# A change to a kernel

A Trainium2 kernel in Tile. Each change is traced through the code before it is run; then its result is given, and at the end why.

## The inputs

From the reference program:

~~~python
D_MODEL = 1024
BATCH = 1
SEQ = 128
DEPTH = 2
DEC_BATCH = 1
DEC_SEQ = 256
PAST_LEN = 128
GRID_W = 64
HEAD_DIM = 64
D_MIX = D_MODEL
GROUP_W = D_MIX // 4
H_A = GROUP_W // HEAD_DIM
H_B = GROUP_W // HEAD_DIM
KV_B = H_B // 2
H_C = GROUP_W // HEAD_DIM
KV_C = H_C // 2
D_HY = GROUP_W
HY_ORDER = 2
HY_IN = (HY_ORDER + 1) * D_HY
SHORT_CONV = 3
FILTER_EMB = 33
FILTER_FW = 64
HY_FAST_DECAY = 0.3
HY_SLOW_DECAY = 1.5
HY_TARGET = 0.01
D_FF = 256 * ((8 * D_MODEL // 3 + 255) // 256)
N_MOD = 9
MLSTM_CHUNK = 64
Q_BLOCK = 128
WINDOW = 128
ROPE_BASE = 10000.0
EPS = 1e-6
IN_SIZES = (GROUP_W, GROUP_W, GROUP_W, GROUP_W, 2 * H_A, 2 * H_A,
            GROUP_W, KV_B * HEAD_DIM, KV_B * HEAD_DIM,
            GROUP_W, KV_C * HEAD_DIM, KV_C * HEAD_DIM,
            HY_IN)
N_IN = sum(IN_SIZES)
F32 = jnp.float32
kernel_name = 'hybrid_diffusion_trunk_step'
_first_inputs = setup_inputs
_narrow_inputs = setup_inputs
~~~

The reference program's inputs, by name, type and shape:

~~~text
x_prompt: float32 [1, 128, 1024]
x_sample: float32 [1, 256, 1024]
state_mlstm_C: float32 [1, 2, 2, 4, 64, 64]
state_mlstm_n: float32 [1, 2, 2, 4, 64]
state_mlstm_m: float32 [1, 2, 2, 4]
cache_gattn_k: float32 [1, 2, 128, 2, 64]
cache_gattn_v: float32 [1, 2, 128, 2, 64]
cache_swa_k: float32 [1, 2, 128, 2, 64]
cache_swa_v: float32 [1, 2, 128, 2, 64]
c: float32 [1, 1024]
c_ctx: float32 [1024]
w_ada: float32 [2, 1024, 9216]
b_ada: float32 [2, 9216]
g_ff1: float32 [2, 1024]
w1_gate: float32 [2, 1024, 2816]
w1_up: float32 [2, 1024, 2816]
w1_down: float32 [2, 2816, 1024]
g_mix: float32 [2, 1024]
w_in: float32 [2, 1024, 2832]
b_gates: float32 [2, 16]
g_mlstm: float32 [2, 256]
g_qnorm: float32 [2, 64]
g_knorm: float32 [2, 64]
sinks: float32 [2, 4]
conv_w: float32 [2, 3, 768]
conv_b: float32 [2, 768]
filt_w1: float32 [2, 33, 64]
filt_b1: float32 [2, 64]
filt_w2: float32 [2, 64, 64]
filt_b2: float32 [2, 64]
filt_w3: float32 [2, 64, 256]
filt_b3: float32 [2, 256]
filt_freq: float32 [2, 64]
hyena_bias: float32 [2, 256]
w_out: float32 [2, 1024, 1024]
g_ff2: float32 [2, 1024]
w2_gate: float32 [2, 1024, 2816]
w2_up: float32 [2, 1024, 2816]
w2_down: float32 [2, 2816, 1024]
g_final: float32 [1024]
~~~

## The kernel

This version passes the check below. Parts that the changes do not touch are left out, as marked.

~~~python
import math
from contextlib import ExitStack
import numpy as np
import concourse.bass as bass
import concourse.tile as tile
from concourse import mybir
from concourse._compat import with_exitstack
F32 = mybir.dt.float32
F32R = mybir.dt.float32r
BF16 = mybir.dt.bfloat16
I32 = mybir.dt.int32
AF = mybir.ActivationFunctionType
ALU = mybir.AluOpType
AX = mybir.AxisListType
P = 128
DM = 1024
KD = DM // P
NP_, NS = 128, 256
NT = NP_ + NS
DEPTH = 2
# ... lines 21 to 23 left out
HD = 64
EPS = 1e-6
NEG = -1.0e30
CW = 256
KC = 4
WCH = KC * CW
# ... lines 30 to 32 left out
C_AQ, C_AK, C_AV, C_AO, C_AI, C_BQ, C_BK, C_CQ, C_CK, C_DU = 0, 256, 512, 768, 1024, 1040, 1296, 1552, 1808, 2064
# ... lines 34 to 83 left out
def trunk_kernel(ctx: ExitStack, tc: tile.TileContext, I: dict, C: dict, O: list):
    nc = tc.nc
    V, S, G, T = nc.vector, nc.scalar, nc.gpsimd, nc.tensor
    const = ctx.enter_context(tc.tile_pool(name="const", bufs=1))
    xp = ctx.enter_context(tc.tile_pool(name="xp", bufs=1))
    wst = ctx.enter_context(tc.tile_pool(name="wst", bufs=4))
    whi = ctx.enter_context(tc.tile_pool(name="whi", bufs=4))
    wlo = ctx.enter_context(tc.tile_pool(name="wlo", bufs=4))
# ... lines 92 to 96 left out
    def mm(name):
        return pmm.tile([P, 512], F32, tag="mm", name=name)
    def small(name):
        return psm.tile([P, 512], F32, tag="sm", name=name)
    def bc(ap, shape):
        return ap.to_broadcast(shape)
# ... lines 103 to 126 left out
    def col(name, i=0, n=1):
        g, r = rows[name]
        return ctile[g][:, r + i:r + i + n]
# ... lines 130 to 135 left out
    ident = cload("ident", [P, P], C["ident"], eng=nc.scalar)
# ... lines 137 to 155 left out
    def residual_in(acc, sqs):
        cols_c()
        S.activation(out=sc[:, :, 0], in_=col("c_ctx", 0, 8), func=AF.Silu)
        S.activation(out=sc[:, :, 1], in_=col("c", 0, 8), func=AF.Silu)
        for b in range(3):
            tb = slice(b * P, (b + 1) * P)
# ... lines 162 to 177 left out
        V.tensor_scalar(out=yi, in0=ai, scalar1=1, scalar2=None, op0=ALU.logical_shift_right)
        V.tensor_scalar(out=yi, in0=yi, scalar1=-1.0, scalar2=float(0x5F3759DF), op0=ALU.mult, op1=ALU.add)
        for _ in range(3):
# ... lines 181 to 184 left out
    def weights(src, nk, ncol, name, paired=False):
        return weights_split(weights_load(src, nk, ncol, name, paired), nk, ncol, name)
    def weights_load(src, nk, ncol, name, paired=False):
        n = nk * ncol
        st = wst.tile([P, WCH], F32, tag="wst", name="st_" + name)
        out = st[:, :n].rearrange("p (k f) -> p k f", k=nk)
        if paired:
            for kv in range(2):
                nc.sync.dma_start(out=out[kv * 64:kv * 64 + 64], in_=src.rearrange("(kv g d) f -> kv d g f", kv=2, g=2)[kv])
        else:
            nc.sync.dma_start(out=out, in_=src.rearrange("(k p) f -> p k f", p=P))
        return st
    split_ins = []
    def weights_split(st, nk, ncol, name):
        n = nk * ncol
        hi = whi.tile([P, WCH], F32R, tag="whi", name="hi_" + name)
        lo = wlo.tile([P, WCH], F32R, tag="wlo", name="lo_" + name)
# ... lines 202 to 204 left out
    def prod3(out, lh, ll, rh, rl, start, stop):
        T.matmul(out, lhsT=lh, rhs=rh, start=start, stop=False)
        T.matmul(out, lhsT=lh, rhs=rl, start=False, stop=False)
        T.matmul(out, lhsT=ll, rhs=rh, start=False, stop=stop)
    def split(src, hi, lo):
        S.copy(hi, src)
        V.tensor_tensor(out=lo, in0=src, in1=hi.bitcast(F32), op=ALU.subtract)
# ... lines 212 to 219 left out
        V.tensor_tensor(out=mp, in0=sums.rearrange("p (k s) -> p k s", s=2), in1=bc(badd[:, l, kt:kt + n].unsqueeze(2), [P, n, 2]), op=ALU.add)
        V.tensor_tensor(out=mp, in0=mp, in1=bc(bmul[:, l, kt:kt + n].unsqueeze(2), [P, n, 2]), op=ALU.mult)
# ... lines 222 to 230 left out
    def ada_reduce_now(acc, l, kt, n):
        pm = sm.tile([P, 6], F32, tag="adasum", bufs=2, name="adasum")
        for s in range(2):
            pt = small(f"ada{l}_{kt}")
# ... lines 235 to 239 left out
    def ada_reduce(acc, l, kt, n):
# ... lines 241 to 249 left out
        pt = small(f"ada{l}_{kt}")
# ... lines 251 to 267 left out
    def stager(pair):
        turn = [0]
# ... lines 270 to 275 left out
    class Filler:
        late = []
        def __init__(self, units, stage):
            self.units, self.stage, self.run, self.credit = list(units), stage, [], 0.0
# ... lines 280 to 309 left out
    class Norm:
        def __init__(self, name, l=0, sh=0, scl=0, early=True, pair=0):
            self.name, self.l, self.sh, self.scl, self.early, self.pair = name, l, sh, scl, early, pair
            self.acc = sm.tile([P, NT], F32, tag="sqacc", bufs=1, name="acc" + name)
# ... lines 314 to 333 left out
        def rms_sum(self):
            st = small("st" + self.name)
            for b in range(3):
                tb = slice(b * P, (b + 1) * P)
# ... lines 338 to 362 left out
        def apply_k(self, k):
            t = sm.tile([P, NT], F32, tag="nt", bufs=3, name="nt")
            for s, (t0, n) in enumerate(STREAMS):
                tb, shift = slice(t0, t0 + n), mcol(self.l, self.sh, s, k)
# ... lines 367 to 377 left out
        for s, (t0, n) in enumerate(STREAMS):
# ... lines 379 to 386 left out
    def ffn(l, wg, wu, wd, gate, name, nm, nxt, units, mid=None, last=None, pre=None):
        with pre["pools"] if pre else ExitStack() as pools:
            ht = pre["ht"] if pre else pools.enter_context(tc.tile_pool(name="ht" + name, bufs=2, reuse_waits="tile"))
            ah, al = [], []
            def hid_tiles(i, f0, f1):
                hid = pools.enter_context(tc.tile_pool(name=f"hid{i}{name}", bufs=1, reuse_waits="tile"))
                for f in range(f0, f1):
                    for q, ts in (("h", ah), ("l", al)):
                        ts.append(hid.tile([P, NT], F32R, name=f"a{q}{f}"))
# ... lines 396 to 399 left out
            rd = 8.0 * len(units[1]) / 24 * 1.03
# ... lines 401 to 415 left out
            for j in range(KF // 2):
                early = j == 0
                first = early and pre
# ... lines 419 to 561 left out
        V.tensor_tensor(out=s1, in0=sA, in1=sB, op=ALU.add)
# ... lines 563 to 565 left out
        V.tensor_scalar(out=arg, in0=a1, scalar1=frc, scalar2=None, op0=ALU.mult)
# ... lines 567 to 579 left out
        V.tensor_scalar(out=s2, in0=ps2[:, :NT], scalar1=col("filt_b2"), scalar2=None, op0=ALU.add)
        V.tensor_scalar(out=arg2, in0=s2, scalar1=fr, scalar2=None, op0=ALU.mult)
# ... lines 582 to 604 left out
    def mixer_constants():
        K = {}
        wmask32 = sm.tile([P, 2 * P], F32, tag="nt", bufs=3, name="wmask32")
        nc.gpsimd.dma_start(out=wmask32, in_=C["wmask"])
        K["wmask"] = const.tile([P, 2 * P], BF16, name="wmask")
        tc.keep_in_program_order(S.copy(K["wmask"], wmask32))
        K["ident16"] = const.tile([P, P], BF16, name="ident16")
        tc.keep_in_program_order(S.copy(K["ident16"], ident))
        for nm_, ap, shape in (("gq", I["g_qnorm"], [P, DEPTH, HD]), ("gk", I["g_knorm"], [P, DEPTH, HD]),
                               ("sinks", I["sinks"], [P, DEPTH, 4])):
            K[nm_] = const.tile(shape, F32, name=nm_)
            nc.gpsimd.dma_start(out=K[nm_], in_=ap.partition_broadcast(P))
        tc.keep_in_program_order(V.tensor_scalar(out=K["gq"], in0=K["gq"], scalar1=0.125, scalar2=None, op0=ALU.mult))
        for nm_ in ("bi", "bf", "m0r"):
            K[nm_] = const.tile([GR, DEPTH], F32, name=nm_)
# ... lines 620 to 625 left out
    GR = GB + 4
    def mixer(l, K, nm, nxt, fill):
        win_l = I["w_in"][l]
        mxs = ExitStack()
        mx = mxs.enter_context(tc.tile_pool(name=f"mx{l}", bufs=1, reuse_waits="tile"))
        am = mxs.enter_context(tc.tile_pool(name=f"at{l}", bufs=1, reuse_waits="tile"))
        mes = ExitStack()
        ml = mes.enter_context(tc.tile_pool(name=f"ml{l}", bufs=1, reuse_waits="tile"))
# ... lines 634 to 638 left out
        def tok_major(ps, c0, name):
            for kc in range(0, KD, 2):
# ... lines 641 to 643 left out
                for b in range(3):
                    tb = slice(b * P, (b + 1) * P)
# ... lines 646 to 666 left out
        for i, c0 in enumerate((C_AQ, C_AK)):
# ... lines 668 to 681 left out
        hh, hl = nm.hh, nm.hl
        ch, cl = (wide(2 * nm.pair + i)[:, :, :NT] for i in range(2))
# ... lines 684 to 695 left out
        G.tensor_copy(out=gpad.rearrange("p (k g f) -> p k g f", k=KD, g=4)[:, :, :, 0:4], in_=gw.rearrange("p k (g f) -> p k g f", g=4))
        gwh, gwl = weights_split(gpad, KD, P, f"gates{l}")
        pg = small("gates")
        for k in range(KD):
            prod3(pg[:, :NT], gwh[:, k, :], gwl[:, k, :], hh[k], hl[k], k == 0, k == KD - 1)
# ... lines 701 to 703 left out
        fg, la, Br, ar, Mr = (grow(t) for t in ("E", "E", "nb", "ga", "nb"))
        S.copy(fg, pg[64:64 + GR, :NT])
        V.tensor_scalar(out=fg, in0=fg, scalar1=K["bf"][:, l:l + 1], scalar2=None, op0=ALU.add)
        V.scalar_tensor_tensor(out=la, in0=fg, scalar=-1.0, in1=fg, op0=ALU.mult, op1=ALU.min)
        S.activation(out=la, in_=la, func=AF.Exp)
        S.activation(out=la, in_=la, func=AF.Ln, bias=1.0)
        V.scalar_tensor_tensor(out=fg, in0=fg, scalar=0.0, in1=la, op0=ALU.min, op1=ALU.subtract)
        def scan(o, i, inits, **ops):
            for r in (slice(0, GB), slice(GB, GR)):
                for (t0, n), init in zip(STREAMS, inits):
                    f = lambda t: t[r, t0:t0 + n] if r.start == 0 else t[r, t0:t0 + n][:, ::-1]
                    one = lambda: bc(ones[r, 0:1], [r.stop - r.start, n])
                    V.tensor_tensor_scan(out=f(o), data0=f(i) if o is Mr else one(), data1=f(i), initial=init if isinstance(init, float) else init[r], **ops)
        scan(Br, fg, (0.0, 0.0), op0=ALU.mult, op1=ALU.add)
        V.scalar_tensor_tensor(out=ar, in0=pg[0:GR, :NT], scalar=K["bi"][:, l:l + 1], in1=Br, op0=ALU.add, op1=ALU.subtract)
        scan(Mr, ar, (0.0, K["m0r"][:, l:l + 1]), op0=ALU.max, op1=ALU.max)
# ... lines 720 to 722 left out
        mt, wr = grow("E"), grow("E")
        V.tensor_tensor(out=mt, in0=Mr, in1=Br, op=ALU.add)
# ... lines 725 to 727 left out
        S.activation(out=em, in_=mt, func=AF.Exp, scale=-1.0)
        S.activation(out=wr, in_=Mr, func=AF.Exp, scale=-1.0, bias=K["m0r"][:, l:l + 1])
        pr = small("prow")
        for i, t in enumerate((ar, em, wr)):
            for b in range(3):
                T.transpose(pr[:, (3 * i + b) * GR:(3 * i + b + 1) * GR], t[:, b * P:(b + 1) * P], ident[:GR, :GR])
        gt = mx.tile([P, 3, 3, 8], F32, name="gt")
        prv = pr[:, 0:9 * GR].rearrange("p (i b g) -> p i b g", i=3, b=3)
        for d in range(2):
            for i in range(3):
                S.copy(gt[:, i, :, d * 4:d * 4 + 4], prv[:, i, :, d * GB:d * GB + 4])
        at, emt, wi = gt[:, 0], gt[:, 1], gt[:, 2, 1:3]
        pvo = [mm(f"pvo{b}") for b in range(3)]
# ... lines 741 to 743 left out
        G.memset(va[:, :, :, HD:HD + 1], 1.0)
        for b in range(3):
            S.copy(va[:, b, :, 0:HD], pvo[b][:, 0:256].rearrange("p (h d) -> p h d", h=4))
        for b in range(3):
            S.activation(out=so[:, b, :], in_=pvo[b][:, 256:512], func=AF.Sigmoid)
        V.tensor_tensor(out=so, in0=so, in1=bc(gsml.unsqueeze(1), [P, 3, 256]), op=ALU.mult)
        Cn = ml.tile([P, 2, 2, 2, HD + 1], F32, name="Cn")
        G.memset(Cn, 0.0)
        for d in range(2):
            for par in range(2):
                r = slice(par * 64, par * 64 + 64)
                nc.gpsimd.dma_start(out=Cn[r, :, d, par, 0:HD], in_=I["state_mlstm_C"][0, l, d].rearrange("(hh par) d e -> par d hh e", par=2)[par])
                nc.gpsimd.dma_start(out=Cn[r, :, d, par, HD:HD + 1],
                                    in_=I["state_mlstm_n"][0, l, d].rearrange("(hh par) (d o) -> par d hh o", par=2, o=1)[par],
                                    allow_slow_non_contiguous=True)
        scP = ml.tile([P, 4, P], F32, name="scP")
        for par in range(2):
            pP = small("pP")
            r = slice(par * 64, par * 64 + 64)
            for c in range(2):
                T.matmul(pP[:, c * P:(c + 1) * P], lhsT=qk[r, 2 + c, 0:NP_], rhs=qk[r, c, 0:NP_], start=True, stop=True)
            S.copy(scP[:, par::2, :], pP[:, 0:256].rearrange("p (h t) -> p h t", h=2))
        kS = ml.tile([P, 4, HD], F32, tag="kS", name="kS")
        pk = small("pk")
        for m in range(2):
            T.transpose(pk[:, m * P:(m + 1) * P], qk[:, 2 + m, 0:NP_], ident)
        S.copy(kS, pk[:, 0:256].rearrange("p (h d) -> p h d", h=4))
        kw = ml.tile([P, 2, 4, HD], F32, name="kw")
        hs = ml.tile([P, 3, 256], F32, name="hs")
        inter = [sm.tile([P, 2, 3 * P], F32, tag="adacc", bufs=2, name="inter").rearrange("p a c -> p (a c)")[:, :8 * (HD + 1)]
                 .rearrange("p (d h e) -> p d h e", d=2, h=4) for _ in range(2)]
        for b in range(2):
            for c in range(2):
                pI = small("pI")
                T.matmul(pI[:, :4 * (HD + 1)], lhsT=qk[:, c, (b + 1) * P:(b + 2) * P], rhs=Cn[:, c].rearrange("p d h e -> p (d h e)"), start=True, stop=True)
                V.tensor_tensor(out=inter[b][:, :, 2 * c:2 * c + 2, :], in0=pI[:, :4 * (HD + 1)].rearrange("p (d h e) -> p d h e", d=2, h=2),
                                in1=bc(wi[:, b, :].rearrange("p (d h) -> p d h", d=2)[:, :, 2 * c:2 * c + 2].unsqueeze(3), [P, 2, 2, HD + 1]), op=ALU.mult)
        pSs = {}
        for h in range(4):
            c = h // 2
            if h % 2 == 0:
                for hh_ in (h, h + 1):
                    pSs[hh_] = small("pS")
                for s in range(2):
                    for hh_ in (h, h + 1):
                        r = slice((hh_ % 2) * 64, (hh_ % 2) * 64 + 64)
# ... lines 790 to 793 left out
            for d in range(2):
# ... lines 795 to 797 left out
                E = ml.tile([P, 512], F32, tag="E", bufs=2, name="E")
# ... lines 799 to 801 left out
                def diff(o, i, bias, mask):
                    V.scalar_tensor_tensor(out=o, in0=i, scalar=bias, in1=mask, op0=ALU.subtract, op1=ALU.add)
                two = lambda ap: ap.rearrange("p (b t) -> p b t", b=2)
                diff(E[:, 0:128], nb[:, 0:NP_], a(0), md)
                if d == 0:
                    diff(two(E[:, 128:384]), tsw, a(1), two(cmask[:, 0:256]))
                    diff(E[:, 384:512], nb[:, 256:384], a(2), md)
                else:
                    diff(E[:, 128:256], nb[:, 128:256], a(1), md)
                    diff(two(E[:, 256:512]), tsw, a(2), two(cmask[:, 256:512]))
                S.activation(out=E, in_=E, func=AF.Exp, scale=-1.0)
                V.tensor_scalar(out=kw[:, d, h, :], in0=kS[:, h, :], scalar1=E[:, 127:128] if d == 0 else E[:, 0:1], scalar2=None, op0=ALU.mult)
                V.tensor_tensor(out=E[:, 0:128], in0=scP[:, h, :], in1=E[:, 0:128], op=ALU.mult)
                V.tensor_tensor(out=E[:, 128:512], in0=pS[:, d * 128:d * 128 + 384], in1=E[:, 128:512], op=ALU.mult)
                po = small("poq")
                terms = (((0, 0),), ((1, 256),), ((1, 128), (2, 384))) if d == 0 else (((0, 0),), ((1, 128), (2, 384)), ((2, 256),))
                for b in range(3):
                    for i, (sb, off) in enumerate(terms[b]):
                        T.matmul(po[:, b * 65:(b + 1) * 65], lhsT=E[:, off:off + P], rhs=va[:, sb, h, :], start=(i == 0), stop=(i == len(terms[b]) - 1))
                num = ml.tile([P, 3, HD + 1], F32, tag="num", bufs=2, name="num")
                S.copy(num[:, 0, :], po[:, 0:65])
                for b in range(1, 3):
                    V.tensor_tensor(out=num[:, b, :], in0=po[:, b * 65:(b + 1) * 65], in1=inter[b - 1][:, d, h, :], op=ALU.add)
                den = ml.tile([P, 3], F32, tag="den", bufs=2, name="den")
                V.tensor_tensor(out=den, in0=num[:, :, HD], in1=emt[:, :, g], op=ALU.max)
                V.scalar_tensor_tensor(out=den, in0=num[:, :, HD], scalar=-1.0, in1=den, op0=ALU.mult, op1=ALU.max)
                V.reciprocal(out=den, in_=den)
                hv = hs[:, :, h * HD:(h + 1) * HD]
                if d == 0:
                    V.tensor_tensor(out=hv, in0=num[:, :, 0:HD], in1=bc(den.unsqueeze(2), [P, 3, HD]), op=ALU.mult)
                else:
                    V.tensor_tensor(out=num[:, :, 0:HD], in0=num[:, :, 0:HD], in1=bc(den.unsqueeze(2), [P, 3, HD]), op=ALU.mult)
                    V.tensor_tensor(out=hv, in0=hv, in1=num[:, :, 0:HD], op=ALU.add)
        rh = head_rstd(lambda b: hs[:, b, :], 4, "mh")
        V.tensor_tensor(out=so, in0=so, in1=hs, op=ALU.mult)
        V.tensor_tensor(out=hs.rearrange("p b (h d) -> p (b h) d", h=4), in0=so.rearrange("p b (h d) -> p (b h) d", h=4),
                        in1=bc(rh.rearrange("p b h -> p (b h)").unsqueeze(2), [P, 12, HD]), op=ALU.mult)
        to_cat(hs, 0)
        for d in range(2):
            pc = small("pc")
            for h in range(4):
                T.matmul(pc[:HD, h * 65:(h + 1) * 65], lhsT=kw[:, d, h, :], rhs=va[:, 0, h, :], start=True, stop=True)
            cs = ml.tile([HD, 4, HD + 1], F32, tag="cs" if d == 0 else "kS", name="cs")
            S.copy(cs, pc[:HD, 0:260].rearrange("p (h e) -> p h e", h=4))
            nc.scalar.dma_start(out=O[2][0, l, d].rearrange("h d e -> d h e"), in_=cs[:, :, 0:HD])
            nc.scalar.dma_start(out=O[3][0, l, d].rearrange("h (d o) -> d h o", o=1), in_=cs[:, :, HD:HD + 1], allow_slow_non_contiguous=True)
        QW = 2 * NT
        PAIRS = [(b, g) for b in (1, 2, 0) for g in range(2)]
        class Group:
            def __init__(self, grp):
                self.isB = isB = grp == "B"
                pa = [mm(f"pa{b}") for b in range(3)]
                tok_major(pa, C_BQ if isB else C_CQ, f"{grp}{l}")
                self.kc = am.tile([P, 2 * HD], F32, tag="kc" + grp, name="kc")
                self.vc = am.tile([P, 2, HD], F32, tag="vc" + grp, name="vc")
                ksrc, vsrc = (I["cache_gattn_k"], I["cache_gattn_v"]) if isB else (I["cache_swa_k"], I["cache_swa_v"])
                nc.gpsimd.dma_start(out=self.kc, in_=ksrc[0, l].rearrange("t h d -> t (h d)"))
                nc.gpsimd.dma_start(out=self.vc, in_=vsrc[0, l])
                raw = [am.tile([P, 384], F32, tag="raw", bufs=3, name="raw") for b in range(3)]
                self.vt = vt = am.tile([P, 3, 2, HD], F32, tag="vt" + grp, name="vt")
                for b in range(3):
                    S.copy(raw[b], pa[b][:, 0:384])
                    S.copy(vt[:, b], pa[b][:, 384:512].rearrange("p (h d) -> p h d", h=2))
                ko, vo = (5, 6) if isB else (7, 8)
                nc.scalar.dma_start(out=O[vo][0, l], in_=vt[:, 0])
                self.qT = am.tile([P, QW + 4 * P], F32, tag="qT" + grp, name="qT")
                rr = head_rstd(lambda b: raw[b], 6, "qn") if isB else None
                self.blocks = {}
                for b in (1, 2, 0):
                    hat = am.tile([P, 6, HD], F32, tag="hat", bufs=3, name="hat")
                    qv = hat[:, 0:4, :].rearrange("p (g kv) d -> p kv g d", g=2)
                    rq = raw[b][:, 0:256].rearrange("p (kv g d) -> p kv g d", kv=2, g=2)
                    rk = raw[b][:, 256:384].rearrange("p (h d) -> p h d", h=2)
                    kh = hat[:, 4:6, :]
                    if b == 0:
                        kh = am.tile([P, 2, HD], F32, tag="ko", name="ko") if isB else rk
                    if isB:
                        rn = raw[b].rearrange("p (h d) -> p h d", h=6)
                        V.tensor_tensor(out=rn, in0=rn, in1=bc(rr[:, b, :].unsqueeze(2), [P, 6, HD]), op=ALU.mult)
                        V.tensor_tensor(out=qv, in0=rq, in1=bc(K["gq"][:, l:l + 1, :].unsqueeze(1), [P, 2, 2, HD]), op=ALU.mult)
                        V.tensor_tensor(out=kh, in0=rk, in1=bc(K["gk"][:, l:l + 1, :], [P, 2, HD]), op=ALU.mult)
                    else:
                        S.mul(qv, rq, 0.125)
                        if b:
                            S.copy(kh, rk)
                    if b == 0:
                        nc.gpsimd.dma_start(out=O[ko][0, l], in_=kh)
                    else:
                        cosb = rope[:, b - 1, 0:1, :]
                        sinb = rope[:, b - 1, 1, :].rearrange("p (a h f) -> p a h f", a=2, h=2)
# ... lines 892 to 901 stand in the diff
                for j, src in enumerate(self.blocks[b]):
                    T.transpose(p[:, j * P:(j + 1) * P], src.rearrange("p h d -> p (h d)"), ident)
                S.copy(self.qT[:, :3 * NT].rearrange("p (j t) -> p j t", j=3)[:, :, b * P:(b + 1) * P], p[:, :NT].rearrange("p (j t) -> p j t", j=3))
            def cached(self):
# ... lines 906 to 960 stand in the diff
        hy = hes.enter_context(tc.tile_pool(name=f"hy{l}", bufs=1, reuse_waits="tile"))
        dftf = load_dft(hy)
        dfti128 = cload("dfti128", [96, 256], C["dfti128"], hy)
        dfti256 = hy.tile([P, 2, 512], F32, name="dfti256")
        nc.gpsimd.dma_start(out=dfti256[:, 0, :], in_=C["dfti256"][0:P, :])
# ... lines 966 to 1007 stand in the diff
            for si, L, blks, nft in HPARTS:
# ... lines 1009 to 1014 stand in the diff
                    pb = hy.tile([P, 2, P], F32, tag="hb", name="hb")
                    V.tensor_tensor(out=pa[:fn], in0=X, in1=H[:fn], op=ALU.mult)
                    V.tensor_tensor(out=pb[:fn], in0=X, in1=H[:fn, ::-1, :], op=ALU.mult)
                    Y = hy.tile([P, 2, P], F32, tag=f"Y{si}_{f0}", name="Y")
                    V.tensor_tensor(out=Y[:fn, 0, :], in0=pa[:fn, 0, :], in1=pa[:fn, 1, :], op=ALU.subtract)
                    V.tensor_tensor(out=Y[:fn, 1, :], in0=pb[:fn, 0, :], in1=pb[:fn, 1, :], op=ALU.add)
                    yt[si, f0] = Y
                    yield
            py = bank("py")
            for si, L, t0, parts in ((0, 128, 0, ((0, 96, dfti128),)), (1, 256, 128, ((0, 128, dfti256[:, 0, :]), (128, 64, dfti256[:, 1, :])))):
                seq = [(f0, fn, D, ri) for f0, fn, D in parts for ri in range(2)]
# ... lines 1026 to 1078 stand in the diff
                p = [mm(f"pwo{m}") for m in range(4)]
                for i, k0 in enumerate((0, 2, 4, 6)):
                    w_src = I["w_out"][l][k0 * P:(k0 + 2) * P, q * 512:(q + 1) * 512]
                    w = weights(w_src, 2, 512, f"wo{l}{q}{k0}", paired=k0 in (2, 4))
                    for m in range(4):
                        for k in range(2):
                            prod3(p[m][:, :NT], w[0][:, k, m * P:(m + 1) * P], w[1][:, k, m * P:(m + 1) * P], ch[:, k0 + k, :], cl[:, k0 + k, :],
                                  i == 0 and k == 0, i == 3 and k == 1)
                        if i < 3:
                            next(last, None)
                for m in range(4):
                    resid(4 * q + m, p[m], l, 5)
                    nxt.prep(4 * q + m)
        hes.close()
        mxs.close()
    def units(l, k0, k1):
        return [(l, k, min(3, k1 - k)) for k in range(k0, k1, 3)]
    n0 = Norm("a0", 0, 0, 1)
    p0 = {"g": [mm(f"pg{m}") for m in range(2)], "u": [mm(f"pu{m}") for m in range(2)]}
    p0["pools"] = ExitStack()
    p0["ht"] = p0["pools"].enter_context(tc.tile_pool(name="hta0", bufs=2, reuse_waits="tile"))
    p0["shift"] = sm.tile([P, 2, 2, 2], F32, tag="shift", bufs=1, name="shift")
    K = {}
    def start(sp):
        w0, wa = {}, {}
        def load_ada(part, cc):
            wa[part, cc] = sp.tile([P, KD, CW], F32, tag="w", name="wst0")
            ada_load(wa[part, cc], 0, part * KD + 2 * cc, 2)
        rows_ = {}
        def ada_pe(part, cc):
            for _ in ada_pe_halves(part, cc):
                pass
        def ada_pe_halves(part, cc):
            pr = small("adar")
            for k in range(KD):
                if k == KD // 2:
                    yield
                T.matmul(pr[:2, :CW], lhsT=sc[:, k, :], rhs=wa[part, cc][:, k, :], start=(k == 0), stop=(k == KD - 1))
            rows_[part, cc] = sp.tile([2, CW], F32, tag="adarow", bufs=2, name="adarow")
            S.copy(rows_[part, cc], pr[:2, :CW])
            yield
        def ada_pe_finish(part, cc):
            pm = small("adat")
            for m in range(2):
                T.transpose(pm[:, 2 * m:2 * m + 2], rows_[part, cc][:, m * P:(m + 1) * P], ident[:2, :2])
            ada_finish(0, part * KD + 2 * cc, 2, pm[:, :4])
        def gained(k0, k1):
            for k in range(k0, k1):
                n0.gained(k)
        def applied(cc):
            ks = (2 * cc, 2 * cc + 1)
            ts = [sm.tile([P, NT], F32, tag="nt", bufs=3, name="nt") for _ in ks]
            for k, t in zip(ks, ts):
                for s, (t0, n) in enumerate(STREAMS):
                    tb = slice(t0, t0 + n)
                    V.scalar_tensor_tensor(out=t[:, tb], in0=x[k][:, tb], scalar=mcol(0, n0.scl, s, k), in1=n0.r[:, tb], op0=ALU.mult, op1=ALU.mult)
            for k, t in zip(ks, ts):
                for s, (t0, n) in enumerate(STREAMS):
                    S.activation(out=n0.hh[k][:, t0:t0 + n], in_=t[:, t0:t0 + n], func=AF.Identity, bias=mcol(0, n0.sh, s, k))
            for k, t in zip(ks, ts):
                for s, (t0, n) in enumerate(STREAMS):
                    tb = slice(t0, t0 + n)
                    V.scalar_tensor_tensor(out=n0.hl[k][:, tb], in0=t[:, tb], scalar=mcol(0, n0.sh, s, k), in1=n0.hh[k][:, tb].bitcast(F32), op0=ALU.add, op1=ALU.subtract)
        def join(m):
            p0.setdefault("sums", {})[m] = early_sums(p0["ht"], p0, m, n0.r)
        def products(cc, half=None):
            for k in (2 * cc, 2 * cc + 1) if half is None else (2 * cc + half,):
                for m in range(2):
                    for q in "gu":
                        w = w0[q, k // KC]
                        prod3(p0[q][m][:, :NT], w[0][:, k % KC, m * P:(m + 1) * P], w[1][:, k % KC, m * P:(m + 1) * P],
                              n0.xh[:, k, :NT], n0.xl[:, k, :NT], k == 0, k == KD - 1)
        def load_w(kc):
            for q in "gu":
                w0[q, kc] = weights_load(I["w1_gate" if q == "g" else "w1_up"][0][kc * KC * P:(kc + 1) * KC * P, 0:CW], KC, CW, f"pre{q}{kc}")
        def load_next():
            return {q: weights_load(I["w1_gate" if q == "g" else "w1_up"][0][0:KC * P, CW:2 * CW], KC, CW, f"pre1{q}") for q in "gu"}
        def split_next(st):
            p0["ahead"] = {(1, 0): {q: weights_split(st[q], KC, CW, f"pre1{q}") for q in "gu"}}
        def split_w(kc):
            for q in "gu":
                w0[q, kc] = weights_split(w0[q, kc], KC, CW, f"pre{q}{kc}")
        def ada_dve(part, cc):
            acc = ada_acc()
            for k in range(KD):
                ada_product(acc, wa[part, cc], 2, k)
                yield
            ada_reduce_now(acc, 0, part * KD + 2 * cc, 2)
            yield
        def shift_rows():
            sh = sp.tile([P, KD, 34], F32, tag="sh", bufs=1, name="sh")
            shr = sp.tile([P, KD, 34], F32R, tag="shr", bufs=1, name="shr")
            G.memset(sh, 0.0)
            fold = sp.tile([34, 2], F32, tag="fold", bufs=1, name="fold")
            G.memset(fold, 0.0)
            S.copy(fold[0:2, :], ident[0:2, 0:2])
            S.copy(fold[32:34, :], ident[32:34, 32:34])
            yield
            pr = small("shrow")
            b = mod[:, 0, 0:KD, :]
            S.copy(shr[:, :, 0:2], b)
            V.tensor_tensor(out=sh[:, :, 32:34], in0=b, in1=shr[:, :, 0:2].bitcast(F32), op=ALU.subtract)
            S.copy(shr[:, :, 2:34], sh[:, :, 2:34])
            for kc in range(0, KD, KC):
                for i, q in enumerate("gu"):
                    for k in range(kc, kc + KC):
                        w = w0[q, k // KC]
                        for n, h in ((34, 0), (2, 1)) if k < KD - 1 else ((2, 1), (34, 0)):
                            T.matmul(pr[:n, i * CW:(i + 1) * CW], lhsT=shr[:, k, 0:n], rhs=w[h][:, k % KC, :], start=(i == 0 and k == 0 and h == 0), stop=(i == 1 and k == KD - 1 and h == 0))
                if kc == 0:
                    yield
            row = sp.tile([34, 2 * CW], F32, tag="shrow", bufs=1, name="shrow")
            S.copy(row, pr[:34, :])
            pm = small("shcol")
            for i in range(4):
                T.matmul(pm[:, 2 * i:2 * i + 2], lhsT=row[:, i * P:(i + 1) * P], rhs=fold, start=True, stop=True)
            S.copy(p0["shift"], pm[:, 0:8].rearrange("p (q m s) -> p q m s", q=2, m=2))
            yield
# ... lines 1197 to 1209 left out
        next(shift)
        def steps(g, n):
            for _ in range(n):
                next(g)
# ... lines 1214 to 1216 left out
        next(a11)
        ada_pe_finish(1, 0)
        st = n0.rms_sum()
        gained(0, 2)
        next(a11)
        r = n0.rms_root(st)
# ... lines 1223 to 1227 left out
        products(0)
        ada_pe_finish(1, 2)
        steps(a00, 1)
        gained(4, 6)
        ada_pe(1, 3)
        steps(a00, 1)
        ada_pe_finish(1, 3)
        products(1)
        steps(a00, 1)
        gained(6, 7)
        steps(a00, 1)
        gained(7, 8)
        steps(a00, 4)
        ada_pe(0, 2)
        steps(a01, 2)
        next(a00)
        ada_pe_finish(0, 2)
        products(2)
        steps(a01, 2)
        n0.rbcast(r)
        steps(a01, 4)
        ada_pe(0, 3)
        next(a01)
        ada_pe_finish(0, 3)
        products(3, 0)
        next(shift)
        products(3, 1)
        applied(0)
        split_next(next_w)
        next(shift)
# ... lines 1258 to 1262 left out
    cols_m = columns("m", [("conv_w", I["conv_w"].rearrange("l j (k p) -> (l j k) p", p=P), 36, nc.gpsimd),
                           ("conv_b", row128(I["conv_b"]), 12, nc.gpsimd), ("hy_b", row128(I["hyena_bias"]), 4, nc.gpsimd),
                           ("g_mix", row128(I["g_mix"]), 16, nc.gpsimd), ("g_ff2", row128(I["g_ff2"]), 16, nc.gpsimd)])
    with tc.tile_pool(name="start", bufs=6, reuse_waits="tile") as sp, tc.manual_schedule():
# ... lines 1267 to 1269 left out
    next(filters)
    def between(j, half):
# ... lines 1272 to 1295 left out
    for l in range(DEPTH):
        nx = Norm(f"m{l}", l, 3, 4, pair=nm.pair)
        ffn(l, I["w1_gate"], I["w1_up"], I["w1_down"], 2, f"a{l}", nm, nx, plan["a", l], between if l == 0 else None, pre=p0 if l == 0 else None)
        nm, nx = nx, Norm(f"b{l}", l, 6, 7, pair=1 - nx.pair)
        mixer(l, K, nm, nx, Filler(plan["m", l], small_stage))
        nm = nx
        nx = Norm("a1", 1, 0, 1, pair=nm.pair) if l == 0 else Norm("fin", early=False, pair=nm.pair)
# ... lines 1303 to 1324 left out
def kernel(**inputs):
# ... lines 1326 to 1337 left out
    for i, shape in enumerate(_OUTS):
        outs.append(nc.dram_tensor(f"out_{i}_dram", shape, F32, kind="ExternalOutput").ap())
# ... lines 1340 to 1343 left out
~~~

## The check

Each version is built for the chip and then run in the instruction-level simulator with its race detector on. The run must end, and the outputs must be finite and agree with the reference within bounds. A version can fail by a data race, a semaphore race, a deadlock, NaN or inf, wrong values, a read of memory that it has not written, or a refusal by the build. The simulator fills memory that was never written with NaN and refuses most reads of bytes that still belong to an earlier tile. Tile gives a tile its slot at its first write; tiles of one tag take their slots in the order in which the code first writes them, while other ready work may be reordered; a deadlock over slots is found when the kernel is built.

## Change 1, to the kernel above

~~~diff
--- before.py
+++ after.py
@@ -892,10 +892,11 @@
                         t = am.tile([P, 6, HD], F32, tag="rt", bufs=2, name="rt")
                         hv = hat.rearrange("p n (a h f) -> p n a h f", a=2, h=2)
                         tv = t.rearrange("p n (a h f) -> p n a h f", a=2, h=2)
+                        E = V if isB else G
                         for hf in range(2):
-                            V.tensor_tensor(out=tv[:, :, :, hf, :], in0=hv[:, :, :, 1 - hf, :], in1=bc(sinb[:, :, hf, :].unsqueeze(1), [P, 6, 2, 16]), op=ALU.mult)
-                        V.tensor_tensor(out=hat, in0=hat, in1=bc(cosb, [P, 6, HD]), op=ALU.mult)
-                        V.tensor_tensor(out=hat, in0=hat, in1=t, op=ALU.add)
+                            E.tensor_tensor(out=tv[:, :, :, hf, :], in0=hv[:, :, :, 1 - hf, :], in1=bc(sinb[:, :, hf, :].unsqueeze(1), [P, 6, 2, 16]), op=ALU.mult)
+                        E.tensor_tensor(out=hat, in0=hat, in1=bc(cosb, [P, 6, HD]), op=ALU.mult)
+                        E.tensor_tensor(out=hat, in0=hat, in1=t, op=ALU.add)
                     self.blocks[b] = [hat[:, 0:2, :], hat[:, 2:4, :], kh]
             def queries(self, b):
                 p = mm("pqT")
@@ -906,55 +907,63 @@
                 p = mm("pkc")
                 T.transpose(p[:, :P], self.kc, ident)
                 S.copy(self.qT[:, QW + 3 * P:], p[:, :P])
-            def scores(self, b, g):
-                isB, qT = self.isB, self.qT
-                n = P if b == 0 else 3 * P
+        class Pair:
+            def __init__(self, gr, b, g):
+                self.gr, self.b, self.g = gr, b, g
+                self.n = P if b == 0 else 3 * P
+                self.sink = 0 if gr.isB else 1
+            def scores(self):
+                gr, b, g, n = self.gr, self.b, self.g, self.n
+                isB, qT = gr.isB, gr.qT
                 k0 = QW if b == 0 else QW + P
-                ss = [small("s") for _ in range(2)]
+                self.ss = [small("s") for _ in range(2)]
+                for kv, s in enumerate(self.ss):
+                    r = slice(kv * 64, kv * 64 + 64)
+                    T.matmul(s[:, 0:n], lhsT=qT[r, g * NT + b * P:g * NT + (b + 1) * P], rhs=qT[r, k0:k0 + n], start=True, stop=isB or b == 0)
+                if not isB:
+                    far = P if b == 1 else 0
+                    for s in self.ss if b else ():
+                        T.matmul(s[:, far:far + P], lhsT=K["ident16"], rhs=K["wmask"][:, (b - 1) * P:b * P], start=False, stop=True)
+                    for kv, s in enumerate(self.ss):
+                        T.matmul(s[:, n:n + 1], lhsT=ident, rhs=K["sinks"][:, l, 2 * kv + g:2 * kv + g + 1], start=True, stop=True)
+            def maxima(self):
+                n = self.n + self.sink
+                self.st = am.tile([P, 4], F32, tag="ast", bufs=4, name="ast")
+                for kv, s in enumerate(self.ss):
+                    V.tensor_reduce(out=self.st[:, kv:kv + 1], in_=s[:, :n], axis=AX.X, op=ALU.max, negate=True)
+            def exps(self):
+                n = self.n + self.sink
+                self.pe = [am.tile([P, NT + 1], F32, tag="pe", bufs=2, name="pe") for _ in range(2)]
+                for kv, s in enumerate(self.ss):
+                    S.activation(out=self.pe[kv][:, :n], in_=s[:, :n], func=AF.Exp, bias=self.st[:, kv:kv + 1], accum_out=self.st[:, 2 + kv:3 + kv])
+            def recip(self):
+                V.reciprocal(out=self.st[:, 2:4], in_=self.st[:, 2:4])
+            def turn(self):
                 for kv in range(2):
-                    r = slice(kv * 64, kv * 64 + 64)
-                    T.matmul(ss[kv][:, 0:n], lhsT=qT[r, g * NT + b * P:g * NT + (b + 1) * P], rhs=qT[r, k0:k0 + n], start=True, stop=isB or b == 0)
-                if not isB:
-                    for kv in range(2):
-                        if b:
-                            far = P if b == 1 else 0
-                            T.matmul(ss[kv][:, far:far + P], lhsT=K["ident16"], rhs=K["wmask"][:, (b - 1) * P:b * P], start=False, stop=True)
-                    for kv in range(2):
-                        T.matmul(ss[kv][:, n:n + 1], lhsT=ident, rhs=K["sinks"][:, l, 2 * kv + g:2 * kv + g + 1], start=True, stop=True)
-                    n += 1
-                pes = []
-                for kv, s in enumerate(ss):
-                    st = am.tile([P, 2], F32, tag="ast", bufs=4, name="ast")
-                    nmx, den = st[:, 0:1], st[:, 1:2]
-                    V.tensor_reduce(out=nmx, in_=s[:, :n], axis=AX.X, op=ALU.max, negate=True)
-                    pe = am.tile([P, NT + 1], F32, tag="pe", bufs=2, name="pe")
-                    S.activation(out=pe[:, :n], in_=s[:, :n], func=AF.Exp, bias=nmx, accum_out=den)
-                    V.reciprocal(out=den, in_=den)
-                    n_ = P if b == 0 else 3 * P
-                    S.activation(out=pe[:, :n_], in_=pe[:, :n_], func=AF.Identity, scale=den)
-                    pes.append(pe)
-                return ss, pes
-            def turned(self, b, ss, pes):
-                pts = []
-                n = P if b == 0 else 3 * P
+                    for j in range(self.n // P):
+                        T.transpose(self.ss[kv][:, j * P:(j + 1) * P], self.pe[kv][:, j * P:(j + 1) * P], ident)
+            def copies(self):
+                n = self.n
+                self.pt = [am.tile([P, NT], F32, tag="pts", bufs=2, name="pts") for _ in range(2)]
+                V.tensor_copy(out=self.pt[0][:, :n], in_=self.ss[0][:, :n])
+                S.copy(self.pt[1][:, :n], self.ss[1][:, :n])
+            def values(self):
+                gr = self.gr
+                vs = (gr.vt[:, 0],) if self.b == 0 else (gr.vt[:, 1], gr.vt[:, 2], gr.vc)
                 for kv in range(2):
-                    for j in range(n // P):
-                        T.transpose(ss[kv][:, j * P:(j + 1) * P], pes[kv][:, j * P:(j + 1) * P], ident)
-                    t = am.tile([P, NT], F32, tag="pts", bufs=2, name="pts")
-                    if kv:
-                        S.copy(t[:, :n], ss[kv][:, :n])
-                    else:
-                        V.tensor_copy(out=t[:, :n], in_=ss[kv][:, :n])
-                    pts.append(t)
-                return pts
-            def valued(self, b, g, ss, pts):
-                vs = (self.vt[:, 0],) if b == 0 else (self.vt[:, 1], self.vt[:, 2], self.vc)
-                o = ss[0][:, NT:NT + P]
+                    T.matmul(self.ss[1][kv * 64:kv * 64 + 64, NT:NT + P], lhsT=bc(self.st[:, 2 + kv:3 + kv], [P, HD]), rhs=ident, start=True, stop=True)
                 for j, v in enumerate(vs):
                     for kv in range(2):
-                        T.matmul(o[kv * 64:kv * 64 + 64, :], lhsT=v[:, kv, :], rhs=pts[kv][:, j * P:(j + 1) * P], start=(j == 0), stop=(j == len(vs) - 1))
-                k = (2 if self.isB else 4) + g
-                split(o, ch[:, k, b * P:(b + 1) * P], cl[:, k, b * P:(b + 1) * P])
+                        T.matmul(self.ss[0][kv * 64:kv * 64 + 64, NT:NT + P], lhsT=v[:, kv, :], rhs=self.pt[kv][:, j * P:(j + 1) * P],
+                                 start=(j == 0), stop=(j == len(vs) - 1))
+            def divided(self):
+                self.rd = am.tile([P, P], F32, tag="rd", bufs=2, name="rd")
+                self.t = am.tile([P, P], F32, tag="ot", bufs=2, name="ot")
+                S.copy(self.rd, self.ss[1][:, NT:NT + P])
+                V.tensor_tensor(out=self.t, in0=self.ss[0][:, NT:NT + P], in1=self.rd, op=ALU.mult)
+            def out(self):
+                k, tb = (2 if self.gr.isB else 4) + self.g, slice(self.b * P, (self.b + 1) * P)
+                split(self.t, ch[:, k, tb], cl[:, k, tb])
         groups = [Group("B"), Group("C")]
         mes.close()
         hes = ExitStack()
@@ -966,42 +975,42 @@
         nc.gpsimd.dma_start(out=dfti256[0:64, 1, :], in_=C["dfti256"][P:192, :])
         UW = NT + 3
         SEGS = ((0, NP_, 1), (NP_, NS, 130))
-        def hyena_in(m, uc):
-            for g in (1, 2, 0):
-                c0 = C_DU + g * 256 + m * P
-                w = weights(win_l[:, c0:c0 + P], KD, P, f"du{l}{m}{g}")
-                p = mm(f"pdu{g}")
-                for k in range(KD):
-                    prod3(p[:, :NT], w[0][:, k, :], w[1][:, k, :], hh[k], hl[k], k == 0, k == KD - 1)
-                    if k < KD - 1:
-                        yield
-                t6 = 2 * g + m
-                u = hy.tile([P, UW], F32, tag="hu", bufs=2, name="hu")
-                for c in (0, 129, 386):
-                    G.memset(u[:, c:c + 1], 0.0)
-                for t0, n, o0 in SEGS:
-                    S.copy(u[:, o0:o0 + n], p[:, t0:t0 + n])
-                o = hy.tile([P, UW], F32, tag=f"uc{g}", bufs=1 if g == 2 else 2, name=f"uc{g}")
-                n = UW - 2
-                cw = lambda j: col("conv_w", (l * 3 + j) * 6 + t6)
+        hus = [hy.tile([P, UW], F32, name=f"hu{i}") for i in range(2)]
+        for u in hus:
+            for c in (0, 129, 386):
+                G.memset(u[:, c:c + 1], 0.0)
+        INPUTS = [(m, g) for m in range(2) for g in (1, 2, 0)]
+        ucs = [{}, {}]
+        def convolved(i, p):
+            m, g = INPUTS[i]
+            t6 = 2 * g + m
+            u = hus[i % 2]
+            o = hy.tile([P, UW], F32, tag=f"uc{g}", bufs=1 if g == 2 else 2, name=f"uc{g}")
+            n = UW - 2
+            cw = lambda j: col("conv_w", (l * 3 + j) * 6 + t6)
+            def first():
+                for t0, n_, o0 in SEGS:
+                    S.copy(u[:, o0:o0 + n_], p[:, t0:t0 + n_])
                 S.activation(out=o[:, 1:1 + n], in_=u[:, 1:1 + n], func=AF.Identity, scale=cw(1), bias=col("conv_b", l * 6 + t6))
+            def second():
                 V.scalar_tensor_tensor(out=o[:, 1:1 + n], in0=u[:, 0:n], scalar=cw(0), in1=o[:, 1:1 + n], op0=ALU.mult, op1=ALU.add)
                 V.scalar_tensor_tensor(out=o[:, 1:1 + n], in0=u[:, 2:2 + n], scalar=cw(2), in1=o[:, 1:1 + n], op0=ALU.mult, op1=ALU.add)
-                uc[g] = o
+                ucs[m][g] = o
                 if g == 2:
-                    V.tensor_tensor(out=uc[1][:, 1:386], in0=uc[1][:, 1:386], in1=uc[2][:, 1:386], op=ALU.mult)
-                yield
+                    V.tensor_tensor(out=ucs[m][1][:, 1:386], in0=ucs[m][1][:, 1:386], in1=o[:, 1:386], op=ALU.mult)
+            return first, second
         def hyena(m, uc, bank):
             Hs = {}
             for key in ((0, 0), (1, 0), (1, 128)):
                 hd = Hd[l, key[0], key[1]]
-                Hs[key] = hy.tile([P, 2, P], F32, tag=f"Hs{key[0]}_{key[1]}", name="Hs")
+                Hs[key] = hy.tile([P, 2, P], F32, tag=f"Hs{key[0]}_{key[1]}", bufs=2, name="Hs")
                 nc.gpsimd.dma_start(out=Hs[key][:hd.shape[0]], in_=hd.rearrange("p (r c) -> p r c", r=2)[:, :, m * P:(m + 1) * P])
             z = uc[1]
             zt = hy.tile([P, 3, P], F32, tag="zt", name="zt")
             pz = bank("pz")
             for b, t0 in enumerate((1, 130, 258)):
                 T.transpose(pz[:, b * P:(b + 1) * P], z[:, t0:t0 + P], ident)
+            yield
             S.copy(zt, pz[:, :NT].rearrange("p (b c) -> p b c", b=3))
             yield
             yt = {}
@@ -1009,6 +1018,7 @@
                 for f0, fn in nft:
                     pX = bank("pX")
                     forward_dft(pX, dftf, L, f0, fn, zt, blks, P)
+                    yield
                     H = Hs[si, f0]
                     X = pX[:fn, 0:256].rearrange("p (r c) -> p r c", r=2)
                     pa = hy.tile([P, 2, P], F32, tag="ha", name="ha")
@@ -1026,53 +1036,116 @@
                 for i, (f0, fn, D, ri) in enumerate(seq):
                     T.matmul(py[:, t0:t0 + L], lhsT=yt[si, f0][:fn, ri, :], rhs=D[:fn, ri * L:(ri + 1) * L],
                              start=(i == 0), stop=(i == len(seq) - 1))
+            yield
             yd = hy.tile([P, NT], F32, tag="hut", name="yd")
             for t0, n, o0 in SEGS:
                 V.scalar_tensor_tensor(out=yd[:, t0:t0 + n], in0=z[:, o0:o0 + n], scalar=col("hy_b", l * 2 + m), in1=py[:, t0:t0 + n], op0=ALU.mult, op1=ALU.add)
                 V.tensor_tensor(out=yd[:, t0:t0 + n], in0=yd[:, t0:t0 + n], in1=uc[0][:, o0:o0 + n], op=ALU.mult)
             split(yd, ch[:, 6 + m, :], cl[:, 6 + m, :])
             yield
-        ucs = [{}, {}]
-        def filling():
-            yield from hyena_in(0, ucs[0])
-            first = hyena(0, ucs[0], mm)
-            for i, _ in enumerate(hyena_in(1, ucs[1])):
-                if i % 4 == 3:
-                    next(first, None)
+        aux, wdu = [], {}
+        def du_load(i):
+            if i < len(INPUTS):
+                m, g = INPUTS[i]
+                c0 = C_DU + g * 256 + m * P
+                wdu[i] = weights_load(win_l[:, c0:c0 + P], KD, P, f"du{l}{m}{g}")
+        def du_split(i):
+            n = KD * P
+            hi = whi.tile([P, WCH], F32R, tag="whi", name=f"hi_du{l}{i}")
+            lo = wlo.tile([P, WCH], F32R, tag="wlo", name=f"lo_du{l}{i}")
+            st = wdu[i]
+            def first():
+                S.copy(hi[:, :n], st[:, :n])
+            def second():
+                V.tensor_tensor(out=lo[:, :n], in0=st[:, :n], in1=hi[:, :n].bitcast(F32), op=ALU.subtract)
+                wdu[i] = tuple(w[:, :n].rearrange("p (k f) -> p k f", k=KD) for w in (hi, lo))
+            return first, second
+        second = []
+        def take():
+            if aux:
+                first, then = aux.pop(0)
+                first()
+                second.append(then)
+        def finished():
+            while second:
+                second.pop(0)()
+        def products():
+            for i in range(len(INPUTS)):
+                while not isinstance(wdu[i], tuple):
+                    take()
+                    finished()
+                du_load(i + 2)
+                if i + 1 < len(INPUTS):
+                    aux.append(du_split(i + 1))
+                p = mm("pdu")
+                for k in range(KD):
+                    prod3(p[:, :NT], wdu[i][0][:, k, :], wdu[i][1][:, k, :], hh[k], hl[k], k == 0, k == KD - 1)
+                    if k < KD - 1:
+                        yield
+                aux.append(convolved(i, p))
                 yield
-            for _ in first:
-                yield
-        between = filling()
-        def products(n):
+        inputs_ = products()
+        def some(n):
             for _ in range(n):
-                next(between, None)
+                next(inputs_, None)
+        pairs = [Pair(gr, b, g) for gr in groups for b, g in PAIRS]
+        ready = set()
+        def queried(i):
+            if i < len(pairs):
+                gr, b = pairs[i].gr, pairs[i].b
+                if (gr, b) not in ready:
+                    ready.add((gr, b))
+                    if b == 1:
+                        gr.cached()
+                    gr.queries(b)
+        du_load(0)
+        du_load(1)
+        first_half = None
+        with tc.manual_schedule(engines={nc.tensor.engine, nc.scalar.engine, nc.vector.engine}):
+            aux.append(du_split(0))
+            some(4)
+            queried(0)
+            some(2)
+            queried(2)
+            some(2)
+            pairs[0].scores()
+            pairs[0].maxima()
+            pairs[0].exps()
+            pairs[0].recip()
+            for i, pr in enumerate(pairs):
+                nx = pairs[i + 1] if i + 1 < len(pairs) else None
+                pr.turn()
+                pr.copies()
+                if nx:
+                    nx.scores()
+                if first_half is None and len(ucs[0]) == 3:
+                    first_half = hyena(0, ucs[0], mm)
+                if first_half:
+                    next(first_half, None)
+                take()
+                some(2 if pr.b else 1)
+                pr.values()
+                if nx:
+                    nx.maxima()
+                    nx.exps()
+                pr.divided()
+                if first_half:
+                    next(first_half, None)
+                finished()
+                pr.out()
+                if nx:
+                    nx.recip()
+                queried(i + 4)
+                some(2 if pr.b else 1)
+            for _ in inputs_:
+                pass
+            while aux:
+                take()
+                finished()
+        if first_half is None:
+            first_half = hyena(0, ucs[0], mm)
         with tc.manual_schedule(engines={nc.tensor.engine}):
-            steps = [(gr, b, g) for gr in groups for b, g in PAIRS]
-            ready = set()
-            def inputs(i):
-                if i < len(steps):
-                    gr, b, g = steps[i]
-                    if (gr, b) not in ready:
-                        ready.add((gr, b))
-                        if b == 1:
-                            gr.cached()
-                        gr.queries(b)
-            products(4)
-            inputs(0)
-            products(2)
-            inputs(2)
-            live = {0: groups[0].scores(*PAIRS[0])}
-            products(2)
-            for i, (gr, b, g) in enumerate(steps):
-                if i + 1 < len(steps):
-                    live[i + 1] = steps[i + 1][0].scores(*steps[i + 1][1:])
-                ss, pes = live.pop(i)
-                pts = gr.turned(b, ss, pes)
-                products(2 if b else 1)
-                gr.valued(b, g, ss, pts)
-                inputs(i + 4)
-                products(2 if b else 1)
-            for _ in between:
+            for _ in first_half:
                 pass
             last = hyena(1, ucs[1], small)
             for q in range(2):
~~~

### Trace

1. Hunks in order.
(a) Group rope: `E = V if isB else G` moves four `tensor_tensor` per block for group C; buffers `hat`, `t`, `rope`.
(b) `Pair` replaces `scores`/`turned`/`valued`: tag "ast" grows to [P,4], "pe" and "pts" keep 2 slots, new "rd" and "ot" ([P,P], 2 slots each). A reciprocal matmul writes `ss[1][.., NT:NT+P]`.
(c) `hus` are two fixed tiles; `convolved(i, p)` gives two closures.
(d) `hyena`: "Hs" has bufs=2, five more yields.
(e) `du_load`, `du_split`, `take`, `finished`, `products`: tags wst, whi, wlo, mm.
(f) A manual schedule over tensor, scalar and vector with a new pair loop, then the old tensor-only region.

2. Rope on GpSimd: are the operands legal? `hat`, `t`, `cosb` and `sinb` lie in SBUF, so the no-PSUM rule of the Trainium skill's GPSIMD Engine Reference is met. Shapes are unchanged ([P,6,2,16] against a broadcast one). Each Q7 core reads its own partitions, and Tile adds the waits. `E` is local to `__init__` and set before use.

3. Deferred normalisation: does the arithmetic hold? `exps` leaves unscaled exponentials in `pe`, with sums in `st[:, 2+kv]`, and `recip` inverts columns 2:4. The new matmul has lhsT [128,64], every column equal to st[:,2+kv], and rhs `ident`: out[m,q] = st[q]. It lands on partitions kv*64..+64 of `ss[1]`, columns 384..511. The value product lands on the same partitions and columns of `ss[0]`, with rows (kv, d) and columns q. `divided` multiplies element by element, so head kv gets its own 1/den. `V.tensor_tensor` takes one PSUM input and one SBUF input (`rd`), as the PSUM page demands.

4. The written-bits. The sink matmul at column n (128 or 384) has start=True after the mask accumulation is over. In `values`, the j loop accumulates in `ss[0]` with kv on different quadrants; the reciprocal matmuls go to `ss[1]`, another bank, so they clear nothing that is open. The transposes of `turn` write over scores that `exps` already read; `values` in `ss[1]` touches no column that `copies` reads. For group C column 384, the old sink, is overwritten after `exps`. Every 384..511 column read in `divided` was just written on all 128 partitions.

5. Pair tiles by order. Iteration i: turn(i) is the last read of pe(i), then nx.exps writes the next two "pe". values(i) is the last read of pts(i), before copies(i+1). ast: one per pair, two live of four. Small banks: ss(i) and ss(i+1) give 4 live; ss(i+2) is written in iteration i+1 after divided(i). The old code held the same four, with `live[i+1]` made before `turned`. No slot waits on a later instruction.

6. Generator by hand. `aux=[split0]`. `some(4)`: wdu[0] is no tuple, so take and finished run split0; load 2, aux=[split1], pdu0 k=0..3. Then k=4,5 and k=6,7, after which conv0 is queued.
Pair 0: take runs split1.first, and `some(2)` finds wdu[1] still no tuple. Could the loop spin? aux holds conv0: take runs its first, finished runs split1.second and conv0.second; the test passes. k=0..3 of i=1.
Pair 1: split2, k=4..7, conv1 queued. Pair 2: conv1, i=2 k=0..3. Pair 3: split3, k=4..7. Pair 4 (b=0): conv2, i=3 k=0,1; ucs[0] has three.
Total steps: 8 before the loop, 8·4 + 4·2 = 40 within, equal to 6·8 = 48.

7. mm banks with `first_half`. Pair 5: pz beside pdu3, zt copied in the same pair. Pairs 6, 7, 8: pX beside one pdu, consumed by the second `next`. Pair 7 runs conv3 before pdu4; aux=[split5]; pair 8 does split5 and queues conv4. Pair 9: py, conv4.first, pdu5, then yd. Pair 6 also makes pqT while pX is already consumed. At most three mm tiles live; `p = [mm(f"pwo{m}") for m in range(4)]` implies at least four. Pairs 10 and 11 end pdu5; the tail drains conv5.

8. Convolution data. `hus` columns 0, 129, 386 are memset; copies fill 1..128 and 130..385, so the activation over 1..385 and the shifted reads 0..384 and 2..386 find written bytes. No later write hits the pads. INPUTS 1 is (0,2): ucs[0][1] exists from conv0. uc2 has one slot: conv4.first rewrites it after conv1.second, the last reader. uc1 and uc0 have two slots for two m. Untagged tiles in a bufs=1 pool are told apart by name, as `name=f"a{q}{f}"` in ffn shows, so hu0 and hu1 do not share a slot.

9. Weight slots. wst: loads i, i+1, i+2 make three of four. whi and wlo: two live. `wdu[i]` becomes the tuple in `second`, before prod3 uses it.

10. `last` now has 10 yields (pz, zt, six for the parts, py, end). In q=0, `next(last, None)` runs 3·4 = 12 times before i==3 reads ch[:, 6..7], so the tenth, which splits into ch[:,7], is in time.

11. Could "hat" deadlock? It has 3 slots and B's blocks hold all until `queries` in the region; C's `S.mul(qv, rq, 0.125)` precedes the region in code yet needs B's transposes, which come after pdu0, which needs split0.first on ScalarE inside the region. If the region's ScalarE work had to follow all earlier ScalarE work, this closes a cycle. `tc.keep_in_program_order(S.copy(...))` marks single instructions, which suggests that C's unmarked `S.mul` may slip in later. Then B's b=1 hat frees at queried(0), b=2 at queried(2), b=0 at queried(4), and C is first needed at queried(6). The builder's code is not printed; this stays a risk.

12. Space. Hs adds 3·1 KiB, rd and ot 2 KiB: about 5 KiB per partition. The total cannot be formed from the printed lines.

13. Names: `second = []` is separate from the inner functions; the loop's `pr` and `nx` replace no later use printed (`nxt` is the norm). `b==1` calls `cached` once per group.

14. Weighing. No wrong index, unwritten byte or late slot was found. The remaining risks are the hat cycle of step 11 and the space of step 12. The riskiest new access is the read of `ss[1][:, NT:NT+P]` in `divided`, closed by the two start=True matmuls in `values`. A pass is forecast.

Verdict before the run: it passes the check (chance of passing: 73 in 100).

### Result

The version passed the check.

## Why change 1 passed

A near version read memory that it had not written, or went out of bounds:

~~~text
RuntimeError: Attempt to read data for sbuf tensor qT_4478 (id: 599) accessed memory that's potentially conflicting with
  - al3_711 (line 395, id: 109)
  - ah4_712 (line 395, id: 110)
~~~

From that version to this one:

~~~diff
--- before.py
+++ after.py
@@ -1107,9 +1107,9 @@
             queried(0)
             some(2)
+            queried(2)
+            some(2)
             pairs[0].scores()
             pairs[0].maxima()
             pairs[0].exps()
-            some(2)
-            queried(2)
             pairs[0].recip()
             for i, pr in enumerate(pairs):
~~~

The place most easily broken is the first score product. `QW` is 768 and `k0` is `QW + P` = 896 for `b=1`, with `n` = 384, so `scores` reads `qT[r, k0:k0 + n]`, columns 896 to 1279. `queries(b)` writes the keys at 768 + 128b: block 1 fills 896 to 1023 and block 2 fills 1024 to 1151. `cached` fills 1152 to 1279. `queried(0)` reaches only `cached` and `queries(1)`; `pairs[2]` is the first pair with `b=2`. So `queried(2)` must stand before `pairs[0].scores()`, and here it does.

The near version ran `queried(2)` after `scores`, `maxima` and `exps`. Columns 1024 to 1151 were then unwritten at the read. The message says the read of `qT` conflicted with `al3` and `ah4`, tiles of the feed-forward `hid_tiles`, so the bytes still belonged to earlier tiles. It does not name the reading instruction, but the first matmul of `scores` is the only printed instruction that reads `qT`. The rule comes from the code's column ranges and from the stated check: most reads of bytes that still belong to an earlier tile are refused. Tile orders a read after writes already traced and cannot order it after one written later in the code. The earlier kernel was protected by `inputs(2)` before `groups[0].scores(*PAIRS[0])`. A chip run of either version is not run.

The trace in hindsight. The forecast was right. No single step decided it: steps 3 to 10 closed the arithmetic, written-bits, slots, generator order and `last` count. None of them worked out which `qT` columns `scores` reads or which `queried` call writes them, so the pass was reached without closing the riskiest read. Step 14 named `ss[1][:, NT:NT+P]` as riskiest instead. The result settles step 11's doubt over a build deadlock on "hat" and step 12's over space, for this build. Step 11 leaned on a guess about how unmarked `S.mul` is ordered; steps 5 and 7 rested on left-out pool sizes.

To carry over. When a software pipeline's prologue is reordered, compute the column range each first read covers and find the call that writes every part of it. A first attention pair with `b=1` also needs the keys of block 2.
